# A change to a kernel

A Trainium2 kernel in Tile. Each change is traced through the code before it is run; then its result is given, and at the end why.

## The inputs

From the reference program:

~~~python
D_MODEL = 2048
BATCH = 1
SEQ = 256
DEPTH = 1
HGRN_WIDTH = D_MODEL // 2
HGRN_HEAD_DIM = 128
HGRN_HEADS = HGRN_WIDTH // HGRN_HEAD_DIM
CHUNK = 64
ATTN_WIDTH = D_MODEL - HGRN_WIDTH
ATTN_HEAD_DIM = 128
ATTN_HEADS = ATTN_WIDTH // ATTN_HEAD_DIM
ATTN_KV_HEADS = 2
KV_WIDTH = ATTN_KV_HEADS * ATTN_HEAD_DIM
WINDOW = 128
ATTN_BLOCK = 128
KEY_SPAN = ATTN_BLOCK + 2 * WINDOW
REL_BUCKETS = 32
REL_MAX_DIST = 128
D_FF = 5632
EPS = 1e-6
NEG_INF = -1e30
IN_SPLITS = (HGRN_WIDTH, HGRN_WIDTH, HGRN_WIDTH, HGRN_WIDTH, HGRN_WIDTH, ATTN_WIDTH, KV_WIDTH, KV_WIDTH)
IN_COLS = sum(IN_SPLITS)
kernel_name = "hymba_hgrn2_swa_macaron_sandwich"
_drawn_inputs = setup_inputs
def setup_inputs(seed: int = 0) -> dict:
    key = jax.random.key(seed)
    ks = jax.random.split(key, 20)
    f32 = jnp.float32
    def w(k, shape, fan_in):
        return jax.random.normal(k, shape, f32) * fan_in ** -0.5
    def gain(k, shape):
        return 1.0 + 0.02 * jax.random.normal(k, shape, f32)
    return {
        "x": jax.random.normal(ks[0], (BATCH, SEQ, D_MODEL), f32),
        "pre_norm_ffn1": gain(ks[1], (DEPTH, D_MODEL)),
        "post_norm_ffn1": gain(ks[2], (DEPTH, D_MODEL)),
        "w_ffn1_gate_up": w(ks[3], (DEPTH, D_MODEL, 2 * D_FF), D_MODEL),
        "w_ffn1_down": w(ks[4], (DEPTH, D_FF, D_MODEL), D_FF),
        "pre_norm_mix": gain(ks[5], (DEPTH, D_MODEL)),
        "post_norm_mix": gain(ks[6], (DEPTH, D_MODEL)),
        "w_mix_in": w(ks[7], (DEPTH, D_MODEL, IN_COLS), D_MODEL),
        "hgrn_lower_bounds_fwd": 0.1 * jax.random.normal(ks[8], (DEPTH + 1, HGRN_WIDTH), f32),
        "hgrn_lower_bounds_bwd": 0.1 * jax.random.normal(ks[9], (DEPTH + 1, HGRN_WIDTH), f32),
        "hgrn_out_norm": gain(ks[10], (DEPTH, HGRN_WIDTH)),
        "attn_sink": 0.5 * jax.random.normal(ks[11], (DEPTH, ATTN_HEADS), f32),
        "w_mix_out": w(ks[12], (DEPTH, HGRN_WIDTH + ATTN_WIDTH, D_MODEL), HGRN_WIDTH + ATTN_WIDTH),
        "pre_norm_ffn2": gain(ks[13], (DEPTH, D_MODEL)),
        "post_norm_ffn2": gain(ks[14], (DEPTH, D_MODEL)),
        "w_ffn2_gate_up": w(ks[15], (DEPTH, D_MODEL, 2 * D_FF), D_MODEL),
        "w_ffn2_down": w(ks[16], (DEPTH, D_FF, D_MODEL), D_FF),
        "rel_bias_table": 0.5 * jax.random.normal(ks[17], (REL_BUCKETS, ATTN_HEADS), f32),
    }
def setup_inputs(seed=0):
    import zlib
    import numpy as np
    out = dict(_drawn_inputs(seed))
    spreads = {}
    factors = {'post_norm_ffn1': 3.557,
     'post_norm_mix': 3.98,
     'hgrn_out_norm': 11.974,
     'attn_sink': 86.2,
     'pre_norm_ffn2': 17.918,
     'post_norm_ffn2': 96.523,
     'rel_bias_table': 2.712}
    for name, (base, spread) in spreads.items():
        noise = np.random.default_rng([zlib.crc32(name.encode()), seed]).standard_normal(out[name].shape)
        drawn = base * np.exp(spread * noise) if base else spread * noise
        out[name] = __import__('jax').numpy.asarray(drawn.astype(out[name].dtype))
    for name, factor in factors.items():
        out[name] = (out[name] * factor).astype(out[name].dtype)
    return out
~~~

## The kernel

This version passes the check below. Parts that the changes do not touch are left out, as marked.

~~~python
import math
from contextlib import ExitStack
import numpy as np
import concourse.bass as bass
import concourse.tile as tile
from concourse import mybir
from concourse.masks import make_identity
from concourse._compat import with_exitstack
F32 = mybir.dt.float32
F32R = mybir.dt.float32r
U8 = mybir.dt.uint8
I32 = mybir.dt.int32
# ... lines 13 to 16 left out
P = 128
D = 2048
T = 256
DFF = 5632
KT = D // P
EPS = 1e-6
# ... lines 23 to 63 left out
):
    nc = tc.nc
    const = ctx.enter_context(tc.tile_pool(name="const", bufs=1))
    xp = ctx.enter_context(tc.tile_pool(name="xp", bufs=1))
    rawp = ctx.enter_context(tc.tile_pool(name="rawp", bufs=3))
    hip = ctx.enter_context(tc.tile_pool(name="hip", bufs=5))
    lop = ctx.enter_context(tc.tile_pool(name="lop", bufs=5))
    psum = ctx.enter_context(tc.tile_pool(name="psum", bufs=4, space=bass.MemoryType.PSUM))
    dram = ctx.enter_context(tc.tile_pool(name="dram", bufs=1, space=bass.MemoryType.DRAM))
    uid = [0]
    def nm(s):
        uid[0] += 1
        return f"{s}_{uid[0]}"
    def pa():
        return psum.tile([P, 512], F32, tag="pa", name=nm("pa"))
    def pb():
# ... lines 80 to 89 stand in the diff
    make_identity(nc, ident)
    ones = const.tile([P, P], F32, tag="ones", name="ones")
    nc.vector.memset(ones, 1.0)
    mhalf = const.tile([P, 4], F32, tag="mhalf", name="mhalf")
    nc.vector.memset(mhalf, -0.5)
    stat = ctx.enter_context(tc.tile_pool(name="stat", bufs=4))
    stat.tile([P, 104], F32, tag="line", name="line", bufs=1)
    idle = stat.tile([P, 512], BF16, tag="jk", name="idle", bufs=1)
    nc.vector.memset(idle, 0.0)
    def busy(n):
        bank = pb()
        for i in range(n):
            nc.tensor.matmul(bank, idle[:, 0:P], idle, start=(i == 0), stop=(i == n - 1))
    xin_cm = tc.tile_pool(name="xin", bufs=1, reuse_waits="tile")
    first_in = xin_cm.__enter__().tile([P, KT + KT * T], F32, tag="xin", name="xin")
    gain1 = first_in[:, 0:KT]
    xin = first_in[:, KT:].rearrange("p (k t) -> p k t", k=KT)
    def load_columns(k, n):
        a, b = (KT if k else 0), KT
        part = slice(a + k * T, b + (k + n) * T)
        nc.sync.dma_start(first_in[:, part], x_columns[:, part])
# ... lines 111 to 113 left out
    load_columns(0, 1)
# ... lines 115 to 117 left out
    rs2, two, rest = (scales[:, 2 * i : 2 * i + 2] for i in range(3))
    ratio = scales[:, 6:7]
    def fetch_tile(raw, src):
        for i in range(2):
            part = slice(i * 1024, (i + 1) * 1024)
            nc.sync.dma_start(raw[:, part], src[:, part])
    def add_second(raw, src):
        nc.gpsimd.dma_start(raw[:, 0:1024], src[:, 512:1536], accum_op=ALU.add)
    def load(src):
        raw = rawp.tile([P, 2048], F32, tag="raw", name=nm("raw"))
        fetch_tile(raw, src)
        return raw
    def split_load(src):
        return split(load(src))
    def split(raw, hp=hip, lp=lop, middle=None):
        hs, ls = [], []
        for i in range(2):
            if i and middle:
                middle()
            h, l = split_half(raw, i, hp, lp)
            hs.append(h)
            ls.append(l)
        return hs, ls
    def split_half(raw, i, hp=hip, lp=lop):
        part = raw[:, i * 1024 : (i + 1) * 1024]
        h = hp.tile([P, 1024], F32R, tag="h", name=nm("h"))
        l = lp.tile([P, 1024], F32R, tag="l", name=nm("l"))
        split_act(h, l, part)
        return h, l
    def split_act(hi, lo, src):
        nc.scalar.copy(hi, src)
        nc.vector.tensor_tensor(lo, src, hi.bitcast(F32), ALU.subtract)
    def rsqrt_of(ssq, scale, eps):
        tot = stat.tile([P, 1], F32, tag="tot", name=nm("tot"))
        nc.vector.tensor_reduce(tot, ssq, axis=AX.X, op=ALU.add)
        v = stat.tile([P, 1], F32, tag="v", name=nm("v"))
        nc.vector.tensor_scalar(v, tot, scale, eps, ALU.mult, ALU.add)
        r = stat.tile([P, 1], F32, tag="r", name=nm("r"))
        nc.gpsimd.tensor_tensor(r, v, mhalf[:, 0:1], ALU.pow)
# ... lines 157 to 168 left out
    def turn(m, q):
        bank = pa() if m == 0 else pb()
        for j in range(4):
            k = q * 4 + j
            nc.tensor.transpose(
                bank[:, j * P : (j + 1) * P], res["X"][:, m, k * P : (k + 1) * P], ident
# ... lines 175 to 177 left out
    def take_views(m, q, gain, xt, bank, js=range(4)):
        for j in js:
# ... lines 180 to 182 left out
            yield src, gain[:, k : k + 1], hi, lo
# ... lines 184 to 186 left out
    def take_lo(*a):
        for src, g, hi, lo in take_views(*a):
            nc.vector.scalar_tensor_tensor(
                lo, src, g, hi.bitcast(F32), ALU.mult, ALU.subtract
# ... lines 191 to 194 left out
    def pre_stats():
        with tc.issue_after(last["act"].ins):
            pre_stats_now()
    squared = {}
    def square_x(m, q):
        if m not in squared:
            squared[m] = (stat.tile([P, 4], F32, tag="ssq", name=nm("ssq")), set())
        ssq, done = squared[m]
        if q not in done:
            done.add(q)
            jk = stat.tile([P, 512], BF16, tag="jk", name=nm("jk"), bufs=1)
            nc.scalar.activation(
                jk, res["X"][:, m, q * 512 : (q + 1) * 512], AF.Square, accum_out=ssq[:, q : q + 1]
            )
    def pre_stats_now():
        for m in range(2):
            for q in range(4):
                square_x(m, q)
            r = rsqrt_of(squared.pop(m)[0], 1.0 / D, EPS)
            last["rs2"] = nc.vector.tensor_copy(rs2[:, m : m + 1], r)
    def power_and_rest():
        for part, a, b in ((two, 0x7F800000, 0), (rest, 0x007FFFFF, 0x3F800000)):
            nc.vector.tensor_scalar(
                part.bitcast(I32), rs2.bitcast(I32), a, b, ALU.bitwise_and, ALU.bitwise_or
            )
        nc.vector.tensor_scalar(
            ratio.bitcast(I32),
            two[:, 0:1].bitcast(I32),
            0x7F800000,
            0x7F800000,
            ALU.bitwise_and,
            ALU.bitwise_xor,
        )
        nc.vector.tensor_scalar(ratio, ratio, two[:, 1:2], 0.5, ALU.mult, ALU.mult)
        nc.vector.tensor_scalar(rest[:, 1:2], rest[:, 1:2], two[:, 0:1], None, ALU.mult)
        nc.vector.tensor_copy(rest[:, 0:1], rs2[:, 0:1])
    def spread_begin(factor, n=2):
        ps = pb()
        for m in range(n):
            nc.vector.tensor_scalar(
                R[:, m * P : (m + 1) * P], ident, factor[:, m : m + 1], None, ALU.mult
            )
        nc.tensor.matmul(ps[:, : n * P], ones, R[:, : n * P], start=True, stop=True)
        return ps[:, : n * P]
    def spread(factor=rs2, n=2):
        nc.vector.tensor_copy(R[:, : n * P], spread_begin(factor, n))
    def xcol(xt, k, part=None):
        t = xt[k // 8][:, k % 8]
        if part is None:
            return t.rearrange("p a t -> p (a t)")
        return t[:, part, :]
    def proj_T_pieces(c0, xt, slot):
        for kh in range(2):
            hs, ls = split_load(mix_tile("T", c0, kh))
# ... lines 249 to 251 left out
            def big(kk, f):
                k = kh * 8 + kk
                nc.tensor.matmul(
                    slot[f], weights(hs, kk, f), xcol(xt, k), start=(k == 0), stop=(k == KT - 1)
                )
            def small(kk, f):
                nc.tensor.matmul(
                    slot[f][:, 0:T],
                    weights(ls, kk, f),
# ... lines 261 to 273 left out
    class LeadN:
        def __init__(self, c0, slot):
            self.c0, self.slot = c0, slot
        def load(self):
            raws = [load(mix_tile("N", self.c0, kc)) for kc in range(2)]
            self.parts = [split(raws[0]), ([], [])]
            self.late = raws[1]
        def more(self, i):
            for part, of in zip(self.parts[1], split_half(self.late, i)):
                part.append(of)
        def pieces(self, m, xt):
            for k in range(8):
                hs, ls = self.parts[k // 4]
                products_N(xt, self.slot, m, k, hs[k % 4 // 2], ls[k % 4 // 2], k % 2 * 512, 512)
                if k % 2:
                    yield
# ... lines 290 to 298 left out
    def proj_N_pieces(c0, xt, slot):
        for kc in range(4):
            hs, ls = split_load(mix_tile("N", c0, kc))
            for m in range(2):
                for kk in range(4):
                    i = kk // 2
                    products_N(xt, slot, m, kc * 4 + kk, hs[i], ls[i], kk % 2 * 512, 512)
# ... lines 306 to 314 left out
    class Blocks:
        ahead = None
        rooms = 4
        def __init__(self, tiles, sums):
            self.tiles, self.sums = tiles, sums
        def begin(self, order, c=None):
            self.order, self.pos, self.seen = order, 0, {}
            self.c = c or [[pa(), pa()], [pb(), pb()]]
            self.p = None
            self.mixed = {u for u in order if u in self.sums}
            at = [i for i, u in enumerate(order) if u in self.mixed]
            some = len(at)
            plain = len(order) - some
# ... lines 328 to 330 left out
            self.of = {}
            for i in range(4):
                self.of["p", i] = 3 * some
                self.of["c", i // 2, i % 2] = 6 * plain + (3 * some if i < 3 else 0)
        def bank(self, at):
            return self.p[at[1]] if at[0] == "p" else self.c[at[1]][at[2]]
        def three(self, at, ah, al, h, l):
            for lhs, rhs in ((ah, h), (ah, l), (al, h)):
                n = self.seen.get(at, 0) + 1
                self.seen[at] = n
                ends = self.of[at] - (self.rest if at[0] == "c" else 0)
                nc.tensor.matmul(
# ... lines 343 to 346 left out
                    stop=n in (ends, self.of[at]),
                    skip_group_check=n > ends,
                )
        def plain(self, u, hs, ls, m, n, k):
            a = self.tiles[u]
            ms = slice(m * P, (m + 1) * P)
            o = (n ^ k) * 512
            cs = slice(o, o + 512)
            self.three(("c", m, n), a[:, k, 0, ms], a[:, k, 1, ms], hs[k][:, cs], ls[k][:, cs])
        def loaded(self, u):
            return load(self.source(u))
        def one_block(self):
            return (
                p.tile([P, 1024], F32R, tag=t, name=nm(t))[:, 0:512]
                for p, t in ((hip, "h"), (lop, "l"))
            )
        def products(self, u, first, lower, upper, last, order=range(7)):
            if not self.p:
                self.p = [pa(), pa(), pb(), pb()]
# ... lines 366 to 411 left out
        def begin_next(self):
            if len(self.ahead) == 1:
                self.ahead.append(self.loaded(self.ahead[0]))
            else:
                self.ahead += split_half(self.ahead[1], 0)
        def work(self, upto, among=None):
            while self.pos < upto:
                u = self.order[self.pos]
                if u in self.mixed:
                    v = self.order[self.pos + 1]
                    if v not in self.mixed and self.pos + 1 < upto:
# ... lines 423 to 426 left out
                else:
                    if self.ahead:
                        _, raw, h, l = self.ahead
                        self.ahead = None
                        hs, ls = zip((h, l), split_half(raw, 1))
                    else:
                        hs, ls = split(self.loaded(u))
                    self.play(u, hs, ls, among)
                self.pos += 1
        def play(self, u, hs, ls, among=None):
            if self.pos == self.after + 1 and not self.within:
# ... lines 438 to 440 left out
            if self.pos in (self.after, self.after + 1):
                places.sort(key=lambda at: at[1:])
            fold = self.fold() if self.within and self.pos == self.after else None
            for i, (k, m, n) in enumerate(places):
# ... lines 445 to 448 left out
                self.plain(u, hs, ls, m, n, k)
# ... lines 450 to 452 left out
    class Pairs(Blocks):
# ... lines 454 to 456 left out
        def __init__(self, w, orders, tiles, sums, room, gain_src, keep=(), near=()):
            super().__init__(tiles, sums)
# ... lines 459 to 461 left out
            self.ssq = [
                stat.tile([P, 4], F32, tag="ssqr", name=nm("ssqr"), bufs=2) for _ in range(2)
# ... lines 464 to 470 left out
        def source(self, u):
            return Pairs.part(self.w, u, self.now)
        @staticmethod
        def part(w, u, now):
# ... lines 475 to 479 left out
        def left_sums(self, u):
# ... lines 481 to 490 left out
            split_act(w[:, :, 0, :], w[:, :, 1, :], self.sums[u])
# ... lines 492 to 499 left out
        def half_gain(self, pool):
            pg = pool.tile([P, 1024], F32, tag="pg", name=nm("pg"), bufs=1)
            cs = slice(self.now * 1024, (self.now + 1) * 1024)
            nc.sync.dma_start(pg, self.gain_src[0:1, cs].broadcast_to([P, 1024]))
# ... lines 504 to 521 left out
        def squares(self, m, n):
            jk = stat.tile([P, 512], BF16, tag="jk", name=nm("jk"), bufs=1)
            q = 2 * self.now + n
            nc.scalar.activation(
                jk, self.c[m][n], AF.Square, accum_out=self.ssq[m][:, q : q + 1]
            )
        def gains(self, m, n, dst=None):
            if dst is None:
                dst = self.y[m, 2 * self.now + n]
            nc.vector.tensor_tensor(
                dst, self.c[m][n], self.pg[:, n * 512 : (n + 1) * 512], ALU.mult
# ... lines 533 to 536 left out
        def second_run(self):
            for m in range(2):
                for n in range(2):
                    self.squares(m, n)
                    self.gains(m, n)
            self.run(1)
        def hold(self, n, raw=None):
            self.held = self.held or []
            order = self.orders[1]
            for _ in range(n):
                u = order[len(order) - self.HELD + len(self.held)]
                raw = raw or load(self.source(u))
                self.held.append((u, *split(raw, hp=self.post, lp=self.post)))
                raw = None
        def fold_after(self, pos):
            self.after = pos
            self.rest = 6 * (len(self.order) - pos - 1)
        def finish(self, mul, post, new_x=None, gain=None, lead=None):
# ... lines 555 to 558 left out
            if self.held is None:
# ... lines 560 to 565 left out
            X = res["X"]
            if lead:
                lead.load()
            r = [None, None]
            y = self.y
            def products(m, n, part):
                for u, k, hs, ls in [
                    (u, k, hs, ls) for u, hs, ls in held for k in range(2)
                ][part]:
                    self.plain(u, hs, ls, m, n, k)
            def squares(m, n):
                self.squares(m, n)
                if n == 1:
                    r[m] = rsqrt_of(self.ssq[m], 1.0 / (D * mul * mul), EPS / (mul * mul))
            gains = self.gains
            def update(m, q):
                sl = slice(q * 512, (q + 1) * 512)
                nc.vector.scalar_tensor_tensor(
                    X[:, m, sl], y[m, q], r[m], X[:, m, sl], ALU.mult, ALU.add
                )
            def most(m):
                part = stat.tile([P, 1], F32, tag="tot", name=nm("most"))
                nc.vector.tensor_reduce(part, self.ssq[m][:, 0:3], axis=AX.X, op=ALU.add)
                v = stat.tile([P, 1], F32, tag="v", name=nm("v"))
                nc.vector.tensor_scalar(
                    v, part, 1.0 / (D * mul * mul), EPS / (mul * mul), ALU.mult, ALU.add
                )
                return v
            def rest_of(m, v):
                squares_only(m, 1)
                nc.vector.scalar_tensor_tensor(
                    v, self.ssq[m][:, 3:4], 1.0 / (D * mul * mul), v, ALU.mult, ALU.add
                )
                r[m] = stat.tile([P, 1], F32, tag="r", name=nm("r"))
                nc.gpsimd.tensor_tensor(r[m], v, mhalf[:, 0:1], ALU.pow)
            squares_only = self.squares
            def update_aside(m, q):
                sl = slice(q * 512, (q + 1) * 512)
                nc.scalar.mul(y[m, q], y[m, q], r[m])
                nc.gpsimd.tensor_tensor(X[:, m, sl], X[:, m, sl], y[m, q], ALU.add)
            ordered = {mybir.EngineType.PE, mybir.EngineType.DVE, mybir.EngineType.Activation}
            every = slice(None)
            if gain is None:
                def store(m, q):
                    sl = slice(q * 512, (q + 1) * 512)
                    nc.sync.dma_start(out[0, m * P : (m + 1) * P, sl], X[:, m, sl])
# ... lines 612 to 614 left out
                def last_part(q, a, b):
                    at = slice(q * 512 + a, q * 512 + b)
                    nc.vector.scalar_tensor_tensor(
                        X[:, 1, at], y[1, q][:, a:b], r[1], X[:, 1, at], ALU.mult, ALU.add
                    )
                    nc.sync.dma_start(out[0, P : 2 * P, at], X[:, 1, at])
                with tc.manual_schedule(engines=ordered):
                    products(0, 0, every)
                    squares(0, 0)
                    gains(0, 0)
                    products(0, 1, every)
                    squares(0, 1)
                    gains(0, 1)
                    products(1, 0, every)
                    squares(1, 0)
# ... lines 630 to 641 left out
                    nc.scalar.dma_start(out[0, P : 2 * P, 0:512], X[:, 1, 0:512])
# ... lines 643 to 649 left out
            def hi(m, q):
                take_hi(m, q, gain, xt, banks[m, q])
            def lo(m, q, js=range(4)):
                take_lo(m, q, gain, xt, banks[m, q], js)
            with tc.manual_schedule(engines=ordered):
                products(0, 0, every)
                squares(0, 0)
                gains(0, 0)
                lead.more(0)
                products(0, 1, every)
                squares(0, 1)
                lead.more(1)
# ... lines 662 to 665 left out
                squares(1, 0)
                gains(1, 0)
                products(1, 1, slice(0, 3))
                turned(0, 0)
                hi(0, 0)
                products(1, 1, slice(3, None))
                lo(0, 0, (0, 1))
                turned(0, 1)
                squares(1, 1)
                hi(0, 1)
                square_x(0, 0)
                square_x(0, 1)
# ... lines 678 to 684 left out
                first, second = lead.pieces(0, xt), lead.pieces(1, xt)
# ... lines 686 to 693 left out
                square_x(1, 0)
                square_x(1, 1)
# ... lines 696 to 707 left out
    def post_pool():
        return tc.tile_pool(name=nm("post"), bufs=4, reuse_waits="tile")
# ... lines 710 to 725 left out
    def even_half(x):
        x = x.rearrange("p k i t -> p (k i) t")[:, :, P:T]
        return nc.vector.tensor_tensor(
            x, x.bitcast(F32), R[:, None, 0:P].to_broadcast([P, 4, P]), ALU.mult
        )
    class Gated(Blocks):
# ... lines 732 to 740 left out
        def source(self, u, g=None):
            g = self.g if g is None else g
            return self.w[g, u]
        def left_sums(self, u):
            return self.sums[u]
        def plan(self):
            self.here = {g: MIXED_IN if g > 1 else MIXED_IN[:3] for g in range(1, NG)}
            for u in self.here[1]:
                self.sums.setdefault(u, None)
# ... lines 750 to 755 left out
            self.raws, self.firsts, self.split_of = {}, {}, {}
            self.lasting = []
            for pool, n in ((rawp, 3), (self.room, 2)):
                for _ in range(n):
                    raw = pool.tile([P, 2048], F32, tag="raw", name=nm("raw"), bufs=n)
                    if pool is rawp:
                        self.lasting.append(raw)
                    self.load_next(raw)
        def load_next(self, raw):
            if self.wanted:
                g, u = self.wanted.pop(0)
                fetch_tile(raw, self.source(u, g))
                self.raws[g, u] = raw
            elif any(raw is one for one in self.lasting):
                self.next_stage(raw)
        def prepare(self, g, u):
            if u not in self.here.get(g, ()):
                return
            raw = self.raws[g, u]
            h, l = (self.room.tile([P, 512], F32R, tag=t, name=nm(t), bufs=3) for t in ("h1", "l1"))
            split_act(h, l, raw[:, 0:512])
            add_second(raw, self.source(u, g))
            self.firsts[g, u] = h, l
        def splits(self, g, u):
            raw = self.raws[g, u]
            got = self.split_of[g, u] = []
            if (g, u) in self.firsts:
                b11, b12, b22, b21 = (raw[:, i * 512 : (i + 1) * 512] for i in range(4))
                got.append(split_half(raw, 1))
# ... lines 785 to 787 left out
                got.append(split_half(raw, 0))
                yield
                got.append(split_half(raw, 1))
                self.load_next(raw)
            else:
                got.append(split_half(raw, 0))
                yield
                got.append(split_half(raw, 1))
                self.load_next(raw)
            yield
        def take(self, g, u):
            got = self.split_of.pop((g, u))
            del self.raws[g, u]
# ... lines 801 to 805 left out
            hs, ls = zip(*got)
            return [
                (lambda k=k, m=m, n=n: self.plain(u, hs, ls, m, n, k))
# ... lines 809 to 815 left out
        def load(self):
            raws = [load(self.source(u)) for u in range(2)]
            self.parts = [split(raws[0]), ([], [])]
            self.late = raws[1]
        def more(self, i):
            for part, of in zip(self.parts[1], split_half(self.late, i)):
                part.append(of)
        def piece(self, u, k, m):
            for n in range(2):
                self.plain(u, *self.parts[u], m, n, k)
        def pieces(self, m, xt):
            self.see(xt)
            for u in range(2):
                for k in range(2):
# ... lines 830 to 836 stand in the diff
            early_cm = tc.tile_pool(name=nm("he"), bufs=NU - LATE - AWAY, reuse_waits="tile")
            early = early_cm.__enter__()
            room_cm = tc.tile_pool(name=nm("gx"), bufs=1, reuse_waits="tile")
            gated.room = room_cm.__enter__()
            hts, sums, away = [], {}, {}
            where_X_was = []
            def room_for(tag):
                return work.tile([P, 512], F32, tag=tag, name=nm(tag))
            def sums_room(u):
                n = MIXED.index(u)
                if n == 0:
                    where_X_was.append(xp.tile([P, 8, 4, P], F32, tag="X", name=nm("sums")))
                return where_X_was[0][:, n]
# ... lines 850 to 863 left out
            def sums_in(u):
# ... lines 865 to 872 left out
                split_act(w[:, :, 0, :], w[:, :, 1, :], ws)
                gated.sums[u] = w
# ... lines 875 to 880 left out
            def units(c, scale):
# ... lines 882 to 886 left out
                def times(m):
                    z = zs[m]
                    nc.vector.scalar_tensor_tensor(
                        z, c[m][1], scale[:, m : m + 1], z, ALU.mult, ALU.mult
# ... lines 891 to 900 left out
                for j in range(2):
                    bank = (pa, pb)[j]()
# ... lines 903 to 911 left out
                for bank in banks:
                    g = len(hts)
                    u = bank.rearrange("p (k t) -> p k t", k=2)
                    if g in MIXED_EARLY:
                        u = room_for("z").rearrange("p (k t) -> p k t", k=2)
                        nc.scalar.copy(u.rearrange("p k t -> p (k t)"), bank)
                    pool = early if AWAY <= g < NU - LATE else late
                    ht = pool.tile([P, 2, 2, T], F32R, tag="ht", name=nm("ht"))
                    split_act(ht[:, :, 0, :], ht[:, :, 1, :], u)
                    hts.append(ht)
                    if g in MIXED_EARLY:
                        sums[g] = sums_of(u, sums_room(g))
                yield
# ... lines 925 to 931 stand in the diff
                if u == 5:
                    gated.work(u + 1, lambda: spread(ratio, 1))
                else:
                    gated.work(u + 1)
                if u == 4:
                    power_and_rest()
                for done in {5: (0, 1, 2, 3, 4), 6: (5, 6), 7: (7,)}.get(u, ()):
                    even(done)
                    if done in MIXED_IN[:2]:
                        sums_in(done)
                if u == 7:
                    sums_in(MIXED_IN[2])
                if u == 5 and aside:
                    aside()
# ... lines 946 to 1009 left out
            coming = [i for _, i in in_order]
            raws, firsts, got = {}, {}, {}
# ... lines 1012 to 1014 left out
            def load_down(raw):
                if coming and (coming[0] < NU + 19 or any(raw is one for one in gated.lasting)):
                    i = coming.pop(0)
                    r, u = steps[i]
                    fetch_tile(raw, Pairs.part(w_dn, u, r))
                    raws[i] = raw
# ... lines 1021 to 1023 left out
            def first_block(i):
                firsts[i] = tuple(rows.one_block())
                split_act(*firsts[i], blocks(raws[i])[0])
            def prepare(i):
                if i < len(steps) and steps[i][1] in added[steps[i][0]]:
                    r, u = steps[i]
                    first_block(i)
                    add_second(raws[i], Pairs.part(w_dn, u, r))
            def splits(i):
# ... lines 1033 to 1035 left out
                raw = raws[i]
                parts = got[i] = []
                b11, b12, b22, b21 = blocks(raw)
                if not as_seven(r, u):
                    parts.append(split_half(raw, 0))
                    yield
                    parts.append(split_half(raw, 1))
# ... lines 1043 to 1053 left out
                parts.append(split_half(raw, 1))
# ... lines 1055 to 1058 left out
                parts.append(split_half(raw, 0))
                yield
                parts.append(split_half(raw, 1))
                load_down(raw)
                yield
            def products(i, among=None):
                r, u = steps[i]
                rows.pos = i - r * NU
                del raws[i]
                if as_seven(r, u):
                    rows.products(u, firsts.pop(i), *got.pop(i))
                else:
                    rows.play(u, *zip(*got.pop(i)), among)
                rows.pos += 1
            waiting = units(gated.c, rs2)
            some(waiting, 2)
            with tc.manual_schedule():
# ... lines 1076 to 1096 left out
                for u in (*MIXED[8:], 17):
                    sums[u] = None
                rows = Pairs(w_dn, orders, hts, sums, work, post_gain, near=MIXED[:2])
# ... lines 1100 to 1105 left out
                    load_down(back.tile([P, 2048], F32, tag="raw", name=nm("raw"), bufs=2))
# ... lines 1107 to 1112 left out
                for i in range(2, 2 * NU - Pairs.HELD):
# ... lines 1114 to 1123 left out
                    if i == NU + 18:
                        rows.hold(1, raws[2 * NU - 2])
# ... lines 1126 to 1128 left out
                    if i in again_at:
                        sums[again_at[i]] = sums_again(again_at[i])
                    if i == 8:
                        rows.half_gain(far["pool"])
                    if i == NU - 1:
                        sums[19] = None
# ... lines 1135 to 1138 left out
                rows.hold(1, raws[2 * NU - 1])
                for _ in fold:
                    pass
            return rows.finish(
                mul=0.5, post=post, new_x=again, gain=gain, lead=lead
            )
    def two_banks():
        return [[pa(), pa()], [pb(), pb()]]
    gated = Gated(w_ffn1_gate_up, two_banks())
    xt = new_xt()
    gated.see(xt)
    with tc.manual_schedule():
        def taken(ks):
            for k in ks:
                hi, lo = (xt[k // 8][:, k % 8, i] for i in range(2))
                g = gain1[:, k : k + 1]
                last["act"] = nc.scalar.mul(hi, xin[:, k], g)
                nc.vector.scalar_tensor_tensor(
                    lo, xin[:, k], g, hi.bitcast(F32), ALU.mult, ALU.subtract
                )
        raw = rawp.tile([P, 2048], F32, tag="raw", name=nm("raw"))
        first = gated.source(0)
        def arrive(i, eng=nc.sync):
            part = slice(i * 512, (i + 1) * 512)
            eng.dma_start(raw[:, part], first[:, part])
        h, l = (
            p.tile([P, 1024], F32R, tag=t, name=nm(t)) for p, t in ((hip, "h"), (lop, "l"))
        )
# ... lines 1167 to 1220 stand in the diff
        nc.gpsimd.dma_start(cols, vectors)
        tab = stat.tile([REL_BUCKETS, HEADS], F32, tag="tab", name="tab", bufs=1)
        nc.gpsimd.dma_start(tab, rel_bias_table)
        rows = rawp.tile([P, 2048], F32, tag="raw", name="bias_rows")
        oh = rows[0:REL_BUCKETS, 0:REL_W]
        ng = rows[0:HEADS, REL_W : 2 * REL_W]
        vec = rows[0:HEADS, 2 * REL_W : 3 * REL_W]
        nc.gpsimd.dma_start(oh, onehot)
        nc.gpsimd.dma_start(ng, negwin)
        bps = pb()
        nc.tensor.matmul(bps[0:HEADS, :], tab, oh, start=True, stop=True)
        nc.vector.tensor_tensor(vec, bps[0:HEADS, :], ng, ALU.add)
        row = dram.tile([HEADS, REL_W], F32, tag="row", name="row")
        nc.gpsimd.dma_start(row, vec)
        later["flat"] = row.rearrange("a r -> (a r)")
    def again_from(src):
        def again():
            res["X"] = new_X()
            for m in range(2):
                nc.sync.dma_start(res["X"][:, m, :], src[m * P : (m + 1) * P, :])
        return again
    kvbanks = [pa(), pa()]
    xt = ffn(
        gated,
        w_ffn1_down,
        post_norm_ffn1,
        again_from(x[0]),
# ... lines 1248 to 1253 stand in the diff
        nc.sync.dma_start(between[m * P : (m + 1) * P, :], res["X"][:, m, :])
    with ExitStack() as s2:
        keepy = s2.enter_context(tc.tile_pool(name="keepy", bufs=1, reuse_waits="tile"))
        mid_cm = tc.tile_pool(name="mid", bufs=1, reuse_waits="tile")
        mid = mid_cm.__enter__()
        scanm = mid.tile([P, 512], BF16, tag="scanm", name="scanm")
        nc.gpsimd.memset(scanm, 1.0)
        sv = scanm.rearrange("p (n c) -> p n c", c=P)
        nc.gpsimd.memset(sv[:, :, 0:1], 0.0)
        trif = mid.tile([P, 512], F32, tag="q", name="trif")
        nc.sync.dma_start(trif, trimask)
        tri = mid.tile([P, 512], U8, tag="tri", name="tri")
# ... lines 1266 to 1277 left out
        def lower_bounds():
            nc.vector.tensor_tensor(e1, e0, e1, ALU.add)
            nc.vector.reciprocal(e1, e1)
            nc.vector.tensor_tensor(lb, e0, e1, ALU.mult)
            nc.vector.tensor_scalar(oml, lb, -1.0, 1.0, ALU.mult, ALU.add)
# ... lines 1283 to 1287 left out
        room = xp.tile([P, 2, 2048], F32, tag="X", name=nm("vr"))
        token_sums = {}
        class Columns(Blocks):
            def __init__(self, name, order, sevens):
# ... lines 1292 to 1295 left out
                self.firsts, self.raws = {}, {}
            def start(self):
                self.begin(self.columns)
            def source(self, u):
                return mix_tile(self.name, u)
            def left_sums(self, u):
                return token_sums[u]
            def fetch(self, u):
                i = self.sevens.index(u)
                if i < 2:
                    self.raws[u] = room[:, i, 0:1024], room[:, i, 1024:2048]
                else:
                    self.raws[u] = tuple(
                        mid.tile([P, 1024], F32, tag=t, name=nm("vr")) for t in ("sc", "g")
                    )
                for i, half in enumerate(self.raws[u]):
                    nc.sync.dma_start(half, self.source(u)[:, i * 1024 : (i + 1) * 1024])
            def prepare(self, u):
                top, _ = self.raws[u]
# ... lines 1315 to 1322 left out
                split_act(*self.firsts[u], top[:, 0:512])
                add_second(top, self.source(u))
            def seven(self, u, aside=None):
                top, bottom = self.raws.pop(u)
                b11, b22, b21 = top[:, 0:512], bottom[:, 0:512], bottom[:, 512:1024]
                if aside:
                    aside()
                lower = split_half(bottom, 0)
                nc.vector.tensor_tensor(b22, b11, b22, ALU.add)
                nc.vector.tensor_tensor(b21, b22, b21, ALU.add)
                upper = split_half(top, 0)
                if aside:
                    aside()
                last = split_half(bottom, 0)
# ... lines 1337 to 1346 left out
        def sum_up(u):
# ... lines 1348 to 1354 left out
            split_act(w[:, :, 0, :], w[:, :, 1, :], sums_of(whole, s))
# ... lines 1356 to 1364 left out
        def turned_keys():
            tp = pb()
# ... lines 1367 to 1372 left out
        with tc.manual_schedule(engines=ordered):
            late = [load(mix_tile("N", 6144, kc)) for kc in (2, 3)]
            parts = [split(late[0]), ([], [])]
            def next_half(i):
                for part, of in zip(parts[1], split_half(late[1], i)):
                    part.append(of)
            def kv(kc, m):
                hs, ls = parts[kc - 2]
                for kk in range(4):
                    products_N(
                        xt, kvbanks, m, kc * 4 + kk, hs[kk // 2], ls[kk // 2], kk % 2 * 512, 512
# ... lines 1384 to 1388 left out
            for m in range(2):
                for q in (2, 3):
                    square_x(m, q)
            rs = [rsqrt_of(squared.pop(m)[0], 1.0 / D, EPS) for m in range(2)]
# ... lines 1393 to 1395 left out
            for m in range(2):
                nc.vector.tensor_copy(rs2[:, m : m + 1], rs[m])
            power_and_rest()
# ... lines 1399 to 1408 left out
            first = [split_half(raw, 0)]
            nc.vector.tensor_copy(R[:, :P], bank)
            even(0)
            first.append(split_half(raw, 1))
# ... lines 1413 to 1417 left out
            for m in range(2):
                by = rs2[:, m : m + 1]
                nc.scalar.mul(kz[:, m, :], kvbanks[m][:, :256], by)
                nc.scalar.mul(va[:, m, :], kvbanks[m][:, 256:], by)
            values.play(0, *zip(*first))
            values.pos = 1
            values.work(2)
            for m in range(2):
                nc.vector.scalar_tensor_tensor(
                    low[:, 0, m, :],
                    kvbanks[m][:, 256:],
                    rs2[:, m : m + 1],
                    va[:, m, :].bitcast(F32),
                    ALU.mult,
# ... lines 1432 to 1445 left out
            raws = [both.loaded(0)]
            both.fetch(6)
            both.prepare(3)
            raws.append(both.loaded(1))
            both.fetch(5)
            values.work(KT // 2, lambda: first.append(split(raws[0])))
# ... lines 1452 to 1458 left out
            both.pos = 1
            bank = spread_begin(rest)
            tp = turned_keys()
            second = split(raws[1])
            sum_up(5)
            split_act(*(t.rearrange("p j t -> p (j t)") for t in kTs), tp)
            nc.vector.tensor_copy(R, bank)
            both.play(1, *second)
            both.pos = 2
# ... lines 1468 to 1478 left out
            for m in range(2):
                by = rest[:, m : m + 1]
                sl = both.c[m][0]
                nc.scalar.activation(g[:, m, :], sl, AF.Sigmoid, scale=by)
                nc.vector.scalar_tensor_tensor(g[:, m, :], sl, by, g[:, m, :], ALU.mult, ALU.mult)
        turned_z = []
        def turn_z():
            yield 8
            for i, bank in enumerate((pa(), pb())):
# ... lines 1488 to 1496 left out
        def side_step(pieces=1):
            wait[0] -= pieces
            while side and wait[0] <= 0:
                n = next(side[0], None)
                if n is None:
# ... lines 1502 to 1507 left out
        def headpair(c0, tag, dst=None, backwards=False):
            sl = [pa(), pa()]
            for _ in proj_T_pieces(c0, xt, sl):
                side_step()
            z = dst
            if z is None:
                z = mid.tile([P, 2, T], F32, tag=tag, name=nm(tag))
            halves_sum(z, sl)
            if backwards:
                y = mid.tile([P, 2, T], F32, tag="ot", name=nm(tag), bufs=2)
                for j in range(2):
                    nc.vector.tensor_tensor(
# ... lines 1520 to 1522 left out
                        ALU.mult,
# ... lines 1524 to 1526 left out
                split_act(h, l, y)
                return h, l
            nc.vector.tensor_tensor(z, z, bcR(), ALU.mult)
# ... lines 1530 to 1537 left out
        wide = xp.tile([P, 2, 1024], F32, tag="X", name=nm("wide"))
        k = wide[:, 0].rearrange("p (d j t) -> p d j t", d=2, t=T)
        dm = wide[:, 1].rearrange("p (d c) -> p d c", d=2)
        def gate_sums(hp, z, src):
            for d in range(2):
                for j in range(2):
                    i = d * 8 + hp * 2 + j
                    nc.vector.tensor_scalar(
# ... lines 1546 to 1549 left out
                        ALU.mult,
# ... lines 1551 to 1553 left out
            nc.vector.tensor_scalar(wide[:, 0], flat, -1.0, 1.0, ALU.mult, ALU.add)
            nc.scalar.activation(flat, flat, AF.Ln)
            cums = []
            for d in range(2):
# ... lines 1558 to 1560 left out
                of = zd if d == 0 else zd[:, ::-1]
                nc.vector.tensor_tensor_scan(to, scanm, of, 0.0, ALU.mult, ALU.add)
# ... lines 1563 to 1572 left out
        def decayed(cums, q):
# ... lines 1574 to 1579 left out
            for d, cum in enumerate(cums):
                nc.vector.tensor_tensor(qd[:, d], flat, qd[:, d], ALU.mult)
                nc.vector.tensor_tensor(
                    kd[:, d], wide[:, 0, d * 512 : (d + 1) * 512], kd[:, d], ALU.mult
# ... lines 1584 to 1597 left out
                nc.vector.tensor_tensor(
                    kx, k[:, d, :, k_from * P : (k_from + 1) * P], kx, ALU.mult
                )
                nc.vector.tensor_tensor(qx, q[:, :, q_to * P : (q_to + 1) * P], qx, ALU.mult)
                ways.append((qd[:, d], kd[:, d], kx, qx))
            return ways
        def hgrn_heads(hp, fw, bw, on):
            ats = []
            scx, scds = pb(), [pb(), pb()]
            for j in range(2):
                base = j * T
                for b in range(2):
                    for d, (qd, kd, kx, qx) in enumerate((fw, bw)):
                        blk = slice(base + b * P, base + (b + 1) * P)
# ... lines 1612 to 1633 left out
            ops = pb()
# ... lines 1635 to 1646 left out
            nc.scalar.activation(on, o4, AF.Square)
            ssq = stat.tile([P, 4], F32, tag="ssq", name=nm("ssqo"))
            nc.vector.tensor_reduce(
                ssq, on.rearrange("p j m v -> p (j m) v"), axis=AX.X, op=ALU.add
            )
            nc.vector.tensor_scalar(ssq, ssq, 1.0 / HD, EPS, ALU.mult, ALU.add)
            rr = stat.tile([P, 4], F32, tag="rr", name=nm("rr"))
            nc.gpsimd.tensor_tensor(rr, ssq, mhalf, ALU.pow)
# ... lines 1655 to 1659 left out
        def gates(half):
            sl = [pa(), pa()]
            for _ in proj_N_pieces(4096 + half * 512, xt, sl):
# ... lines 1663 to 1817 left out
        slots = xp.tile([P, 2, 2048], F32, tag="X", name=nm("slots"))
        raws, first_of = {}, {}
# ... lines 1820 to 1883 left out
        gated = Gated(w_ffn2_gate_up, two_banks())
# ... lines 1885 to 1980 left out
    data = {name: _np.ascontiguousarray(a) for name, a in laid_out.items()}
# ... lines 1982 to 1994 left out
~~~

## The check

Each version is built for the chip and then run in the instruction-level simulator with its race detector on. The run must end, and the outputs must be finite and agree with the reference within bounds. A version can fail by a data race, a semaphore race, a deadlock, NaN or inf, wrong values, a read of memory that it has not written, or a refusal by the build. The simulator fills memory that was never written with NaN and refuses most reads of bytes that still belong to an earlier tile. Tile gives a tile its slot at its first write; tiles of one tag take their slots in the order in which the code first writes them, while other ready work may be reordered; a deadlock over slots is found when the kernel is built. The race detector takes semaphore waits and drains, with what follows from them, as order. Queue order serves between TensorE's matmuls and transposes, except in the row-tile case below; on another engine it does not order a compute instruction's write after an earlier compute instruction's read, whatever the distance. It also counts as data races, when nothing orders them, two engines on one PSUM bank and 32-partition quadrant, reads included; two matmuls from different row tiles of one tiling mode into one bank and quadrant; and two Pool instructions in which different Q7 cores both read or both write the same 16 partitions, the cores being counted from each operand's start partition. A wait on an engine's compute instruction covers its earlier compute instructions. Most reads of SBUF or PSUM bytes last written under another tensor's name are refused, padding included.

## Change 1, to the kernel above

~~~diff
--- before.py
+++ after.py
@@ -80,10 +80,7 @@
         return psum.tile([P, 512], F32, tag="pb", name=nm("pb"))
     def new_X():
         return xp.tile([P, 2, D], F32, tag="X", name=nm("X"))
-    res = {"X": new_X()}
-    def load_x(m, q, n=1):
-        sl = slice(q * 512, (q + n) * 512)
-        nc.sync.dma_start(res["X"][:, m, sl], x[0, m * P : (m + 1) * P, sl])
+    res = {}
     warm = const.tile([P, 4], F32, tag="warm", name="warm")
     nc.vector.memset(warm, 0.0)
     ident = const.tile([P, P], F32, tag="ident", name="ident")
@@ -830,7 +827,7 @@
                     self.piece(u, k, m)
                     yield
             self.pos = 2
-    def ffn(gated, w_dn, post_gain, again, gain=None, lead=None, aside=None):
+    def ffn(gated, w_dn, post_gain, again, gain=None, lead=None, aside=None, stats=pre_stats):
         with ExitStack() as st:
             work = st.enter_context(tc.tile_pool(name=nm("wk"), bufs=1, reuse_waits="tile"))
             late = st.enter_context(tc.tile_pool(name=nm("hl"), bufs=LATE, reuse_waits="tile"))
@@ -925,7 +922,7 @@
             def some(steps, n):
                 for _ in range(n):
                     next(steps)
-            pre_stats()
+            stats()
             nc.scalar.activation(warm[:, 0:2], rs2, AF.Silu)
             last = KT // 2 - 1
             for u in range(gated.pos, KT // 2):
@@ -1167,54 +1164,126 @@
         def half(i):
             cs = slice(i * 512, (i + 1) * 512)
             split_act(h[:, cs], l[:, cs], raw[:, cs])
-        def piece(m, n):
-            gated.plain(0, [h], [l], m, n, 0)
+        def coming(u, a=0, b=2):
+            if a == 0:
+                raws[u] = rawp.tile([P, 2048], F32, tag="raw", name=nm("raw"))
+            for i in range(a, b):
+                part = slice(i * 1024, (i + 1) * 1024)
+                nc.sync.dma_start(raws[u][:, part], gated.source(u)[:, part])
+        def parts(u, i, n=2):
+            if i == 0:
+                gated.parts[u] = ([], [])
+            h, l = (
+                p.tile([P, 1024], F32R, tag=t, name=nm(t)) for p, t in ((hip, "h"), (lop, "l"))
+            )
+            w = 1024 // n
+            for j in range(n):
+                split_act(
+                    h[:, j * w : (j + 1) * w],
+                    l[:, j * w : (j + 1) * w],
+                    raws[u][:, i * 1024 + j * w : i * 1024 + (j + 1) * w],
+                )
+            for part, of in zip(gated.parts[u], (h, l)):
+                part.append(of)
+        def pieces(u, k, n=None):
+            for m in range(2):
+                if n is None:
+                    gated.piece(u, k, m)
+                else:
+                    gated.plain(u, *gated.parts[u], m, n, k)
+        def squares(i):
+            part = xin[:, 4 * i : 4 * i + 4].rearrange("p k t -> p (k t)")
+            nc.scalar.activation(part, part, AF.Square)
+        def add_up(a, n):
+            of = [xin[:, i : i + n].rearrange("p k t -> p (k t)") for i in (a, a + n)]
+            nc.vector.tensor_tensor(*of[:1], *of, ALU.add)
         nc.scalar.activation(warm, warm, AF.Silu)
         arrive(0)
         arrive(1)
         load_columns(1, 1)
         arrive(2)
         arrive(3)
-        raws = [load(gated.source(1))]
-        load_columns(2, 2)
-        raws.append(load(gated.source(2)))
-        load_columns(4, 4)
-        raws.append(load(gated.source(3)))
-        load_x(0, 0, 4)
-        load_columns(8, 8)
-        load_x(1, 0, 4)
-        def pieces(u):
-            for k in range(2):
-                for m in range(2):
-                    gated.piece(u, k, m)
+        raws = {0: raw}
+        load_columns(2, 1)
+        coming(1, 0, 1)
+        load_columns(3, 1)
+        coming(1, 1, 2)
+        load_columns(4, 2)
+        coming(2)
+        load_columns(6, 2)
         taken([0])
         half(0)
-        piece(0, 0)
-        piece(1, 0)
+        gated.parts = {0: ([h], [l])}
+        pieces(0, 0, 0)
         half(1)
-        piece(0, 1)
-        piece(1, 1)
+        pieces(0, 0, 1)
         taken([1])
-        hs, ls = zip((h, l), split_half(raw, 1))
-        gated.parts = {0: (hs, ls)}
-        gated.piece(0, 1, 0)
-        gated.piece(0, 1, 1)
-        taken([2, 3])
-        gated.parts[1] = split(raws[0])
-        pieces(1)
-        taken([4, 5])
-        gated.parts[2] = split(raws[1])
-        pieces(2)
-        taken([6, 7])
-        gated.parts[3] = split(raws[2])
-        pieces(3)
-        for q in range(2):
-            square_x(0, q)
-        taken(range(8, 12))
-        for q in range(2, 4):
-            square_x(0, q)
-        taken(range(12, 16))
-        gated.pos = 4
+        parts_0 = gated.parts[0]
+        for part in parts_0:
+            part[:] = part[:1]
+        h1, l1 = (
+            p.tile([P, 1024], F32R, tag=t, name=nm(t)) for p, t in ((hip, "h"), (lop, "l"))
+        )
+        for j in range(2):
+            cs = slice(j * 512, (j + 1) * 512)
+            split_act(h1[:, cs], l1[:, cs], raw[:, 1024 + j * 512 : 1536 + j * 512])
+        for part, of in zip(parts_0, (h1, l1)):
+            part.append(of)
+        coming(3)
+        load_columns(8, 4)
+        pieces(0, 1, 1)
+        pieces(0, 1, 0)
+        taken([2])
+        parts(1, 0)
+        pieces(1, 0, 0)
+        pieces(1, 0, 1)
+        taken([3])
+        parts(1, 1)
+        coming(4)
+        load_columns(12, 4)
+        pieces(1, 1)
+        taken([4])
+        parts(2, 0, 1)
+        pieces(2, 0)
+        taken([5])
+        parts(2, 1, 1)
+        pieces(2, 1)
+        squares(0)
+        taken([6])
+        parts(3, 0, 1)
+        taken([7])
+        pieces(3, 0)
+        parts(3, 1, 1)
+        squares(1)
+        taken([8, 9])
+        pieces(3, 1)
+        add_up(0, 4)
+        taken([10, 11])
+        parts(4, 0, 1)
+        squares(2)
+        pieces(4, 0)
+        taken([12, 13])
+        parts(4, 1, 1)
+        taken([14, 15])
+        add_up(0, 2)
+        pieces(4, 1)
+        squares(3)
+        add_up(8, 4)
+        add_up(8, 2)
+        add_up(0, 1)
+        add_up(8, 1)
+        total = xin[:, 0]
+        nc.vector.tensor_tensor(total, total, xin[:, 8], ALU.add)
+        sums = pb()
+        for m in range(2):
+            nc.tensor.matmul(
+                sums[:, m : m + 1], total[:, m * P : (m + 1) * P], ones[:, 0:1], start=True, stop=True
+            )
+        mean = stat.tile([P, 2], F32, tag="v", name=nm("mean"))
+        nc.vector.tensor_scalar(mean, sums[:, 0:2], 1.0 / D, EPS, ALU.mult, ALU.add)
+        nc.gpsimd.tensor_tensor(rs2, mean, mhalf[:, 0:2], ALU.pow)
+        power_and_rest()
+        gated.pos = 5
     xin_cm.__exit__(None, None, None)
     later = {}
     def spread_bias():
@@ -1248,6 +1317,7 @@
         gain=gain2,
         lead=LeadN(6144, kvbanks),
         aside=spread_bias,
+        stats=lambda: None,
     )
     between = dram.tile([T, D], F32, tag="between", name="between")
     for m in range(2):
~~~

### Trace

1. The hunks, in order.
- Hunk 1: `res = {"X": new_X()}` becomes `res = {}`, and `load_x` goes. This touches pool `xp`, tag "X" (bufs=1), and the Python dict `res`.
- Hunk 2: `ffn` gains the parameter `stats=pre_stats`.
- Hunk 3: `pre_stats()` becomes `stats()`. This touches `rs2`, `squared` and `last`.
- Hunk 4: the prologue is rewritten. It touches tags "raw" (3 slots), "h" and "l" (5 slots each), `xin`, `xt`, a new PSUM tile `sums` (tag "pb", 4 slots), `mean` (tag "v"), `rs2`, an added `power_and_rest()`, and `gated.pos`, which goes from 4 to 5.
- Hunk 5: the first `ffn` call passes `stats=lambda: None`.

2. Is `res["X"]` read before it exists? The readers are `square_x`, `turn` and `finish`. The prologue's `square_x` calls are removed and `pre_stats` is skipped. The first call passes `again_from(x[0])`, which sets `res["X"] = new_X()` and loads both token halves. It reaches `finish` as `new_x=again`, ahead of `X = res["X"]`. The call itself is in the left-out lines 560 to 565. `sums_room` already takes tag "X" for `where_X_was`, so the first X was dead by then. Its removal frees a slot earlier.

3. Column loads. With `a, b = (KT if k else 0), KT`, `load_columns(k, n)` fills k..k+n-1. The calls cover 0, 1, 2, 3, 4-5, 6-7, 8-11 and 12-15, so all 16 are filled. Each precedes its `taken`: `load_columns(8, 4)` comes before `taken([8, 9])`, and `load_columns(12, 4)` before `taken([12, 13])`.

4. In-place squares against `taken`. `squares(i)` overwrites k = 4i..4i+3.
- `squares(0)` follows `taken([3])`.
- `squares(1)` follows `taken([7])`.
- `squares(2)` follows `taken([10, 11])`.
- `squares(3)` follows `taken([14, 15])`.

Each is a write after ScalarE and VectorE reads of the same tile, `first_in`, which Tile tracks. The same-engine case is `nc.scalar.mul(hi, xin[:, k], g)` followed by the Square. The VectorE `lo` reads `hi` and so waits on the mul, and the Square must wait on `lo`. Order follows through those waits.

5. The sum tree. `add_up(a, n)` writes `of[0] = of[0] + of[1]`.
- (0,4): k0-3 += k4-7, after squares 0 and 1.
- (0,2): k0-1 += k2-3. (0,1): k0 += k1.
- (8,4): k8-11 += k12-15, after `squares(3)`. Then (8,2) and (8,1).
- Finally `total += xin[:, 8]`.

All 16 squares are counted once. Input and output overlap exactly, and both inputs start at partition 0. The slices `xin[:, i : i + n]` are contiguous, so the "(k t)" merge is valid.

6. The matmuls. lhsT is `total[:, m*128:(m+1)*128]`, fp32 [128,128]. rhs is `ones[:, 0:1]`. The output `sums[:, m : m + 1]` holds token m·128+p on partition p, which matches the layout of `rs2[:, m]` from `pre_stats_now`. Can the second `start=True` in the same bank spoil column 0? The Trainium skill, "PSUM — Partial Sum Buffer", states that the first-matmul flag clears the written-bits of the bank and leaves the data. Each group is one matmul with start and stop, so nothing accumulates afterwards. Column 1 starts at byte 4, which is element-aligned. The operands are plain F32, not F32R. The Trainium skill does not say that an fp32 matmul with one output column is refused.

7. `mean` and `rs2`. VectorE reads `sums[:, 0:2]`, a single PSUM input, and both columns are written. GpSimd reads `mean` and `mhalf[:, 0:2]` and writes `rs2`, all in SBUF and all starting at partition 0, so each core keeps its own 16 partitions. `mean` [P,2] fp32 is 8 bytes under tag "v" and pads like the [P,1] tiles. Scale `1.0 / D` and `EPS` equal those of `rsqrt_of(..., 1.0 / D, EPS)`. `rs2` is written before `nc.scalar.activation(warm[:, 0:2], rs2, AF.Silu)`.

8. "pb" slots. `gated.c` holds two. `kvbanks` uses "pa". `sums` takes a third, is read at once and is released. Any `busy` bank is never read and frees after its matmuls. No slot is missing, and live tiles sit in different banks.

9. "raw" slots. Raw 0, 1 and 2 fill the three slots. `coming(3)` is written after the loop that splits `raw[:, 1024 + j*512 : 1536 + j*512]` (1024-1535, then 1536-2047), the last read of raw 0. `coming(4)` follows `parts(1, 1)`, the last read of raw 1. On the sync queue, `load_columns(8, 4)` sits behind `coming(3)`, and raw 0's release needs only `arrive(0..3)` and earlier tiles. `load_columns(12, 4)` sits behind `coming(4)`, and raw 1's release needs `taken([2])`, `taken([3])` and the splits, all fed by earlier DMAs. No cycle forms.

10. "h"/"l" slots. Ten tiles are written in order.
- Tile 6, `parts(2, 1, 1)`, needs tile 1, whose readers are `pieces(0, 0, ·)`.
- Tile 7, `parts(3, 0, 1)`, needs tile 2, read by `pieces(0, 1, ·)`.
- Tile 10, `parts(4, 1, 1)`, needs tile 5, read by `pieces(2, 0)`.

All readers come earlier in program order.

11. Indices in `plain`. `o = (n ^ k) * 512` reads `hs[k]`. For u=0, k=0, n=0 it reads columns 0-511 after `half(0)`. For n=1 it reads 512-1023 after `half(1)`. For k=1 both halves of `h1` are written first. The lists in `gated.parts[0]` are extended in place, so `hs[1]` exists. `a[:, k]` of tile u is xt column 2u+k, provided tiles are pairs as the old `taken([2, 3])` for u=1 indicates. Then `pieces(4, 0)` needs k=8 and `pieces(4, 1)` needs k=9, both taken earlier. The prologue plays u=0..4, three matmuls per (u,k,m,n), and `gated.work` continues from pos 5, so per-bank counts in `seen` still reach `6 * plain`.

12. The loop now runs u=5,6,7. `if u == 4: power_and_rest()` no longer fires, and the prologue's call replaces it. That call comes after `rs2` is written and before `spread(ratio, 1)` at u=5. It runs once, so nothing is applied twice. `even(0..4)` still runs at u=5, after units 0 to 4 have been played, as before.

13. The removed `pre_stats` also set `last["rs2"]` and carried an `issue_after` edge without sync. Inside `ffn`, `last = KT // 2 - 1` is a local integer. Whether a left-out line reads `last["rs2"]` is not shown. The printed lines hold no such reader.

14. Release of `xin`. `xin_cm.__exit__` follows the block, and the last readers are now the two matmuls on `total`. The pool was opened with `reuse_waits="tile"`, and the release depends on all accessors. No SBUF pool grows.

15. Weighing. No printed line shows a race, a slot cycle, an unwritten read or a wrong index. The remaining doubts are a refusal of the one-column fp32 matmul and an unseen reader of `res["X"]` or `last["rs2"]`; neither is shown. The riskiest new access is the in-place Square over `xin`, closed by each `squares(i)` standing after its `taken` calls, for example `taken([14, 15])` before `squares(3)`. The forecast is a pass.

Verdict before the run: it passes the check (chance of passing: 73 in 100).

### Result

The version passed the check.

## Why change 1 passed

A near version read memory that it had not written, or went out of bounds:

~~~text
RuntimeError: Attempt to read data for sbuf tensor scales_111 (id: 14) accessed memory that's uninitialized
~~~

From that version to this one:

~~~diff
--- before.py
+++ after.py
@@ -1283,4 +1283,5 @@
         nc.vector.tensor_scalar(mean, sums[:, 0:2], 1.0 / D, EPS, ALU.mult, ALU.add)
         nc.gpsimd.tensor_tensor(rs2, mean, mhalf[:, 0:2], ALU.pow)
+        power_and_rest()
         gated.pos = 5
     xin_cm.__exit__(None, None, None)
~~~

The most exposed place was the move of `gated.pos` from 4 to 5. The loop `for u in range(gated.pos, KT // 2)` now runs u = 5, 6, 7, so `if u == 4: power_and_rest()` never fires in the first `ffn` call. That function is the only printed writer of `two`, `rest` and `ratio`, which are slices of `scales`. Apart from the added call, the prologue writes only `rs2` of `scales`, through `nc.gpsimd.tensor_tensor(rs2, mean, mhalf[:, 0:2], ALU.pow)`.

The added `power_and_rest()` directly after that line keeps it right. It derives `two` and `rest` from `rs2`, then `ratio` from `two`, before `gated.work(u + 1, lambda: spread(ratio, 1))` at u = 5.

The near version lacks that one line. Its message reports a read of `scales_111` that was uninitialized. The message names the tensor, not the instruction. The reader is likely the `tensor_scalar` in `spread_begin` that takes `factor[:, m : m + 1]`, here `ratio = scales[:, 6:7]`, the first printed read of an unwritten slice. In the original kernel `gated.pos = 4` let the trip u = 4 write it.

The rule comes from the code and the message: for most reads a slice needs a writer before its first read, and a partial write of the tile does not count for the rest. The effect on a chip was not run.

The trace in hindsight. Step 12 decided it: it ran the loop from pos 5, saw the skipped `if u == 4` call, and placed the prologue's replacement before `spread(ratio, 1)`. Step 2's list of readers of `res["X"]` is incomplete: the store into `between` reads it too, after `ffn` has returned. Step 15 ranked the in-place Square as riskiest, while the near run points at step 12's line. Steps 2, 11 and 13 rested on left-out lines (the `new_x` call, tiles as column pairs, readers of `last["rs2"]`), step 8 on where `busy` is called. The pass settles them, and settles that the build accepts the one-column fp32 matmul of step 6.

To carry over. When a change moves a loop's start index, list every `if u == ...` branch that the skipped trips carried, and check that each buffer slice written there gets a new writer before its first read.
